# A change to a kernel

A Trainium2 kernel in raw Bass. Each change is traced through the code before it is run; then its result is given, and at the end why.

## The inputs

From the reference program:

~~~python
D_MODEL = 2048
BATCH = 1
SEQ = 256
DEPTH = 1
N_Q_HEADS = 16
N_KV_HEADS = 4
Q_GROUP = N_Q_HEADS // N_KV_HEADS
HEAD_DIM = 128
WINDOW = 128
BLOCK = 128
ATTN_WIDTH = N_Q_HEADS * HEAD_DIM
KV_WIDTH = N_KV_HEADS * HEAD_DIM
SSM_WIDTH = D_MODEL // 2
SSM_GROUP = 16
SSM_GROUPS = SSM_WIDTH // SSM_GROUP
SSM_STATE = 64
DT_MIN = 1e-3
DT_MAX = 1e-1
PEER_HEADS = 8
N_KEYS = 128
N_EXPERTS = N_KEYS * N_KEYS
PEER_QDIM = 256
PEER_HALF = PEER_QDIM // 2
PEER_TOPK = 16
PEER_TOKEN_BLOCK = 128
RMS_EPS = 1e-6
IN_WIDTH = ATTN_WIDTH + 2 * KV_WIDTH + SSM_WIDTH + 2 * D_MODEL
IN_SPLITS = (ATTN_WIDTH, ATTN_WIDTH + KV_WIDTH, ATTN_WIDTH + 2 * KV_WIDTH,
             ATTN_WIDTH + 2 * KV_WIDTH + SSM_WIDTH,
             ATTN_WIDTH + 2 * KV_WIDTH + SSM_WIDTH + D_MODEL)
MIX_WIDTH = D_MODEL
ATTN_WIDTH_2 = MIX_WIDTH // 2
REC_WIDTH = MIX_WIDTH - ATTN_WIDTH_2
N_ATTN_HEADS = 8
V_HEAD_DIM = ATTN_WIDTH_2 // N_ATTN_HEADS
QK_NOPE_DIM = 128
QK_ROPE_DIM = 64
Q_BLOCK = 128
def setup_inputs(seed=0):
    out = dict(first_inputs(seed))
    for name, value in second_inputs(seed + 1).items():
        if name != "x":
            out[name + "_2"] = value
    return out
def setup_inputs(seed=0):
    import zlib
    import numpy as np
    out = dict(_drawn_inputs(seed))
    spreads = {}
    factors = {'mix_norm_g': 3.569,
     'q_norm_g': 6.414,
     'k_norm_g': 6.442,
     'attn_sink': 3.943,
     'ssm_a_re': 64.0,
     'q_norm_g_2': 2.703,
     'k_head_norm_g_2': 2.68,
     'b_rgate_2': 6.192,
     'b_igate_2': 2.901,
     'ffn_norm_g_2': 7.547,
     'ssm_b_re': 2.902,
     'ssm_b_im': 2.893,
     'ssm_c_re': 2.805,
     'ssm_c_im': 2.923,
     'ffn_norm_g': 4.398,
     'conv_b_2': 3.257,
     'attn_out_norm_g_2': 2.903,
     'rec_out_norm_g_2': 2.909}
    for name, (base, spread) in spreads.items():
        noise = np.random.default_rng([zlib.crc32(name.encode()), seed]).standard_normal(out[name].shape)
        drawn = base * np.exp(spread * noise) if base else spread * noise
        out[name] = __import__('jax').numpy.asarray(drawn.astype(out[name].dtype))
    for name, factor in factors.items():
        out[name] = (out[name] * factor).astype(out[name].dtype)
    return out
~~~

## The kernel

This version passes the check below. Parts that the changes do not touch are left out, as marked.

~~~python
from contextlib import ExitStack
import numpy as np
import concourse.bass as bass
from concourse import mybir
F32 = mybir.dt.float32
I32 = mybir.dt.int32
U32 = mybir.dt.uint32
ALU = mybir.AluOpType
ACT = mybir.ActivationFunctionType
AX = mybir.AxisListType.X
ds = bass.ds
P = 128
T = 256
NT = T // P
# ... lines 15 to 27 left out
PAIRS = 4
NKEY, TOPK, PH = 128, 16, 8
UNITS = NT * PH
TOK_G = P // TOPK
GRP = P // TOK_G
RING = 8
GATHERS = 2 * UNITS * TOPK
DENSE = 32
SKIP = 32768
Q_LORA, KV_LORA, ROPE, NH2 = 512, 256, 64, 8
NOPE = 128
QKD = NOPE + ROPE
W_C = Q_LORA + KV_LORA + ROPE
REC = 1024
CONV = 4
LRU_C = 8.0
ROPE_THETA = 10000.0
PI_A, PI_B = 6.28125, 0.0019340515136718750
PI_C = float(2 * np.pi - PI_A - PI_B)
R_U, R_QKV, R_GATE, R_GLU, R_AO, R_WO, R_PQ = 0, 1, 4, 8, 10, 12, 14
R_IN2, R_MID, R_WO2, R_PQ2 = 16, 19, 20, 22
B_U, B_QKV, B_GLU, B_AO, B_WO, B_PQ = 0, 1, 8, 12, 14, 16
B_IN2, B_UQ, B_WO2, B_PQ2 = 20, 23, 27, 31
BC = 128
CHUNKS = 2 * PH
QUERY_SLOTS = (0, 1, 2, 3, 6, 7)
MORE_USES = (1, 1, 1, 1, -2, -2, 0, 0)
def uses(b, r):
    return r + MORE_USES[b] if isinstance(r, int) and r >= R_IN2 else r
def query_slot(i, r_pq):
    b = QUERY_SLOTS[i % 6]
    return b, uses(b, r_pq) + i // 6
class Steps:
    def __init__(self, eng, sem):
        self.eng, self.sem, self.n = eng, sem, 0
    def add(self, ins):
        ins.then_inc(self.sem, 1)
        self.n += 1
        return self.n
    def wait(self, upto=None):
        upto = self.n if upto is None else upto
        if upto:
            self.eng.wait_ge(self.sem, upto)
    def link(self, ins):
        self.add(ins)
        self.wait()
    def clear(self):
        self.wait()
        self.eng.sem_clear(self.sem)
        self.n = 0
def down_place(u, k):
    return TOPK + (u - 1) * 2 * TOPK + 2 * k + 1 if u else k
def up_place(u, g):
    return TOPK + u * 2 * TOPK + 2 * g if u < UNITS - 1 else GATHERS - TOPK + g
def quarter_at(n):
# ... lines 83 to 93 stand in the diff
    return min(max(n - FIRST_UP, 0) * 4 // 3, 4 * DENSE)
def two_blocks(nc, a, out):
    ctx = ExitStack()
    with ctx:
        def sb(name, cols, dt=F32):
            return ctx.enter_context(nc.sbuf_tensor(name, [P, cols], dt))
        def sem(name):
            return ctx.enter_context(nc.semaphore(name))
        wring = sb("wring", SLOTS * SLOT)
        big = sb("big", SLOTS * SLOT)
        xs = sb("xs", NT * D)
        hs = sb("hs", NT * D)
        ht = sb("ht", KD * T)
        sc = sb("sc", 7168)
        cn = sb("cn", 912)
        wslot = wring[:, :].rearrange("p (s c) -> p s c", s=SLOTS)
        gslot = big[:, :].rearrange("p (s c) -> p s c", s=SLOTS)
        x = xs[:, :].rearrange("p (t c) -> p t c", t=NT)
        h = hs[:, :].rearrange("p (t c) -> p t c", t=NT)
        hT = ht[:, :].rearrange("p (k n) -> p k n", k=KD)
        uT = hs[:, 0:2048].rearrange("p (k n) -> p k n", k=SSM_K)
        yT = hs[:, 2048:4096].rearrange("p (k n) -> p k n", k=SSM_K)
        proj = big[:, 0:14336].rearrange("p (t c) -> p t c", t=NT)
        C_K, C_V, C_GA, C_GB = 2048, 2560, 3072, 5120
        ident = cn[:, 0:128]
        iota_t = cn[:, 128:384]
        mask_b = cn[:, 384:386]
        mask_c = cn[:, 416:544]
        quarter = cn[:, 544:546]
        nslope = cn[:, 546:562]
        sink = cn[:, 562:578]
        nsink = cn[:, 578:594]
        ssm_d = cn[:, 594:602]
        stat = cn[:, 602:634]
        iota16 = cn[:, 128:144]
        ones_c = cn[:, 636:637]
        par = cn[:, 640:752]
        tok_mod = cn[:, 752:760]
        tok_div = cn[:, 760:776]
        col_mask = cn[:, 776:904].rearrange("p (r c) -> p r c", r=4)
        row_a = cn[:, 904:912]
        psum = [ctx.enter_context(nc.psum_tensor(f"bank{i}", [P, 512], F32)) for i in range(8)]
        dense_bank = psum[0:4]
        tb = psum[4:6]
        mb = psum[6:8]
        x_loaded = sem("x_loaded")
        small_loaded = sem("small_loaded")
        wfull = [sem(f"wfull{b}") for b in range(SLOTS)]
        wused = [sem(f"wused{b}") for b in range(SLOTS)]
        pair_evac = [sem(f"pair_evac{g}") for g in range(2)]
        consts_ready = sem("consts_ready")
        gain_loaded = sem("gain_loaded")
        msq_ready = sem("msq_ready")
        rms_ready = sem("rms_ready")
        h_ready = sem("h_ready")
# ... lines 149 to 220 left out
        sel_ready = sem("selections_ready")
        hot_ready = sem("one_hots_ready")
        hot_mm = sem("dense_gates_multiplied")
        gate_copied = sem("dense_gates_copied")
        gate_done = sem("dense_gates_done")
        gate_evac = sem("dense_gates_evacuated")
# ... lines 227 to 268 left out
        def cut(base, sizes):
            at, res = base, []
# ... lines 271 to 324 left out
        w_blocks = sub(rBL).rearrange("p (b g c) -> p b g c", b=2, g=GRP)
# ... lines 326 to 471 left out
        def _(pool):
# ... lines 473 to 478 left out
            st.add(pool.affine_select(out=ident, in_=ident, compare_op=ALU.not_equal, fill=1.0, base=0,
                                      pattern=[[-1, P]], channel_multiplier=1))
            st.link(pool.iota(iota_t, pattern=[[1, T]], base=0, channel_multiplier=0,
# ... lines 482 to 502 left out
            st.link(pool.iota(dist, pattern=[[P, NT], [-1, T]], base=0, channel_multiplier=1,
# ... lines 504 to 506 left out
            for sign in (1, -1):
                st.link(pool.affine_select(out=dist, in_=dist, compare_op=ALU.is_ge, fill=HUGE, base=WINDOW,
                                           pattern=[[-sign * P, NT], [sign, T]], channel_multiplier=-sign))
            pool.sem_inc(dist_ready, 1)
            def slot_free(layer, m):
# ... lines 512 to 518 left out
                if m < TOPK:
                    pool.wait_ge(dots_done, layer * UNITS * TOPK + m + 1)
                elif m >= GATHERS - TOPK:
                    pool.wait_ge(up_used, layer * UNITS * GRP + m - (GATHERS - TOPK) + (UNITS - 1) * GRP + 1)
                elif (m - TOPK) % 2 == 0:
                    pool.wait_ge(up_used, layer * UNITS * GRP + (m - TOPK) // 2 + 1)
                else:
                    pool.wait_ge(dots_done, layer * UNITS * TOPK + TOPK + (m - TOPK) // 2 + 1)
# ... lines 527 to 532 left out
            def popularity_constants(layer):
# ... lines 534 to 536 left out
                st.link(pool.iota(chan, pattern=[[0, 1]], base=0, channel_multiplier=1,
                                  allow_small_or_imprecise_dtypes=True))
                st.link(pool.affine_select(out=below, in_=below, compare_op=ALU.is_gt, fill=0.0, base=0,
                                           pattern=[[-1, P]], channel_multiplier=1))
                pool.sem_inc(pop_const, 1)
            def gathers(layer, down, up):
                base = layer * UNITS
                for u in range(UNITS + 1):
                    for k in range(TOPK):
                        if u:
                            if k == 0:
                                pool.wait_ge(stage_t_ready, base + u)
                            i = (u - 1) * GRP + k
                            fetch(layer, up_place(u - 1, k), up, u_idx[:, i:i + 1])
                        if u < UNITS:
                            if k == 0:
                                pool.wait_ge(stage_ready, base + u + 1)
                            i = u * TOPK + k
# ... lines 555 to 565 left out
            for lo in (0, 2 * P):
                st.link(pool.affine_select(out=causal[:, lo:lo + P], in_=causal[:, lo:lo + P], compare_op=ALU.is_ge,
                                           fill=-HUGE, base=0, pattern=[[-1, P]], channel_multiplier=1))
# ... lines 569 to 572 left out
        def _(pe):
# ... lines 574 to 775 left out
            def turn_early(n):
                pe.wait_ge(spread_ready, n + 1)
                pe.matmul(tb[0][:, 256:256 + GRP], sub(rCA)[:, 0:P], tok_div, start=True, stop=True).then_inc(turned, 1)
            def query_chunk(layer, r_pq, b_pq, i):
# ... lines 780 to 782 left out
                for part in range(4):
# ... lines 784 to 791 left out
                        turn_keys(layer, part)
                    elif part == 0:
                        key_scores(layer, b_pq, i - 1)
                    elif (i, part) == (6, 1):
                        pe.wait_ge(keys_evac, 4 * layer + 4)
                        pe.wait_ge(pop_const, layer + 1)
                        sum_squares(layer, 0)
                    elif (i, part) == (8, 2):
                        sum_squares(layer, 1)
                    elif (i, part) == (9, 1):
                        turn_sums(layer)
                    elif (i, part) == (9, 3):
                        list_product(layer)
                    elif i in (11, 13) and part == 2:
                        turn_early(layer * UNITS + i // 2 - 5)
            def peer_scores(layer, r_pq, b_pq):
                transpose_tiles(h, h_ready, 2 + 4 * layer)
                pe.wait_ge(tb_evac, batches[0])
                for i in range(CHUNKS):
                    query_chunk(layer, r_pq, b_pq, i)
                key_scores(layer, b_pq, CHUNKS - 1)
                pe.wait_ge(sk_evac, CHUNKS * (layer + 1))
            def down_quarter(layer, i):
                r, part = divmod(i, 4)
                bank = dense_out[r // 2 % 2]
                if part == 0:
                    pe.wait_ge(sdn_full[r % 2], 16 * (layer * (DENSE // 2) + r // 2 + 1))
                    if r % 2 == 0 and r >= 4:
                        pe.wait_ge(dd_evac, layer * (DENSE // 2) + r // 2 - 1)
                for k in range(4 * part, 4 * part + 4):
                    mm = pe.matmul(bank[:, (r % 2) * T:(r % 2 + 1) * T], sdn[:, r % 2, k * P:(k + 1) * P], hT[:, k, :],
                                   start=(k == 0), stop=(k == KD - 1), skip_group_check=True)
                if part == 3:
                    mm.then_inc(sdn_used, 1)
            def up_part(layer, i):
                c, r = divmod(i, DENSE)
                m = i // 4
                if i == 0:
                    pe.wait_ge(dd_evac, (layer + 1) * (DENSE // 2))
                    pe.wait_ge(gate_evac, (layer + 1) * GRP)
                if r == 0 and c:
                    pe.wait_ge(du_evac, 8 * layer + 2 * c)
                if r % 4 == 0:
                    pe.wait_ge(sup_full[m % 2], 64 * (layer * (DENSE // 2) + m // 2 + 1))
                for t in range(NT):
                    mm = pe.matmul(dense_out[t][:, :], dense_w[:, r, t * P:(t + 1) * P], sup[:, m % 2, r % 4, :],
                                   start=(r == 0), stop=(r == DENSE - 1))
                if r % 4 == 3:
                    mm.then_inc(sup_used, 1)
            def turn_indices(n):
                pe.wait_ge(spread_ready, n + 1)
                pe.matmul(turn_bank[:, 0:GRP], sub(rCA)[:, 0:P], tok_div, start=True, stop=True).then_inc(turned, 1)
            def turn_weights(n):
                pe.wait_ge(wrep_ready, n + 1)
                pe.matmul(turn_bank[:, GRP:2 * GRP], sub(rWR), tok_div, start=True, stop=True).then_inc(v_done, 1)
# ... lines 847 to 853 stand in the diff
            def dense_gates(layer, hb):
                n, bank = layer * NT * GATE_N + hb, dense_out[hb // 2 % 2]
                pe.wait_ge(hot_ready, 2 * n + 2)
                if hb == 0:
                    pe.wait_ge(dd_evac, (layer + 1) * (DENSE // 2))
                if hb % GATE_N == 0:
                    pe.wait_ge(sel_ready, 2 * (layer * NT + hb // GATE_N + 1))
                if hb % 2 == 0 and n >= 4:
                    pe.wait_ge(gate_copied, n // 2 - 1)
                for j in range(GATE_T):
                    q, col = j % 4, (hb % 2 * 2 + j // 4) * P
                    mm = pe.matmul(bank[32 * q:32 * q + 32, col:col + P], hot_a[:, j, :], hot_b[:, j, :], start=True,
                                   stop=True, skip_group_check=True)
                mm.then_inc(hot_mm, 1)
            def turn_gates(layer, b):
                n = layer * GRP + b
# ... lines 870 to 877 stand in the diff
            def row_sums(layer, u, g):
                m, j = up_place(u, g), g // 4
                if g == 0:
                    pe.wait_ge(stat_ready, layer * UNITS + u + 1)
                if u == PH and g % 4 == 0:
                    pe.wait_ge(acc_used, 32 * layer + 4 * (j + 1))
                pe.wait_ge(row_full[m % RING], 16 * (layer * (GATHERS // RING) + m // RING + 1))
                for q in range(4):
                    mm = pe.matmul(acc_bank[j][32 * q:32 * q + 32, :], w_blocks[:, u % 2, g, :],
                                   gslot[:, m % RING, q * 512:(q + 1) * 512], start=(u % PH == 0 and g % 4 == 0),
                                   stop=(u % PH == PH - 1 and g % 4 == 3), skip_group_check=True)
# ... lines 889 to 899 stand in the diff
                        if u and g == 0:
                            turn_weights(base + u - 1)
                        if gate_batch_at(n - 1) is not None and gate_batch_at(n - 1) % 2:
                            turn_gates(layer, gate_batch_at(n - 1) // 2)
                        if gate_batch_at(n) is not None:
# ... lines 905 to 912 stand in the diff
                            down_quarter(layer, i)
                        for i in range(up_part_at(n), up_part_at(n + 1)):
                            up_part(layer, i)
            peer_scores(0, R_PQ, B_PQ)
            expert_products(0)
            def lru_gates():
                pe.wait_ge(gates_loaded, 32)
                pe.wait_ge(xc_ready, 1)
                for hh in range(NH2):
                    if hh >= 2:
                        pe.wait_ge(gate_act, 2 * (hh - 1))
                    for g in range(2):
                        mm = pe.matmul(mb[hh % 2][:, g * T:(g + 1) * T], w_gates[:, g, hh, :], xcT[:, hh, :],
                                       start=(g == 0), stop=True, skip_group_check=True)
                    mm.then_inc(gate_mm, 1)
            pe.wait_ge(par_loaded, 16 * 7)
            pe.transpose(mb[0][:, 0:80], par_rows, ident[0:80, 0:80]).then_inc(par_t, 1)
            transpose_tiles(h, h_ready, 4)
            pe.wait_ge(tb_evac, batches[0])
            for b in range(SLOTS):
                dense_slot(b, R_IN2, hT, 2 * B_IN2, w_cols=512 if b < 4 else W_C - 512)
            for b in range(SLOTS):
                dense_slot_T(b, R_IN2 + 1, hT, 2 * (B_IN2 + 1))
            for b in range(SLOTS):
                if b == 4:
                    lru_gates()
                dense_slot_T(b, R_IN2 + 2, hT, 2 * (B_IN2 + 2))
            pe.wait_ge(c_ready, 1)
            for t in range(NT):
                for n_tr, lo in ((4, 0), (2, 4)):
                    n = batches[0]
                    pe.wait_ge(tb_evac, n - 1)
                    for j in range(n_tr):
                        tr = pe.transpose(tb[n % 2][:, j * P:(j + 1) * P],
                                          c2[:, t, (lo + j) * P:(lo + j + 1) * P], ident)
                    tr.then_inc(tb_filled, 1)
                    batches[0] += 1
            pe.wait_ge(tb_evac, batches[0])
            for b in range(7):
                pair = b % 2
                pe.wait_ge(pair_evac[pair], 2 * (B_UQ + b // 2))
                pe.wait_ge(wfull[b], 16 * (uses(b, R_MID) + 1))
                lo, kt = (0, 4) if b < 3 else (4, 2)
                for k in range(kt):
                    for t in range(NT):
                        mm = pe.matmul(dense_bank[2 * pair + t][:, :], cT[:, lo + k, t * P:(t + 1) * P],
                                       wslot[:, b, k * 512:(k + 1) * 512], start=(k == 0), stop=(k == kt - 1))
                mm.then_inc(wused[b], 1)
            pe.sem_inc(wused[7], 1)
            def branch_sums(sq, n):
                pe.wait_ge(sq_ready, n)
                for t in range(NT):
                    for k in range(8):
                        mm = pe.matmul(mb[0][:, t:t + 1], k3(sq)[:, k, t * P:(t + 1) * P], ones_c,
                                       start=(k == 0), stop=(k == 7), skip_group_check=True)
# ... lines 968 to 1018 left out
        def _(act):
# ... lines 1020 to 1111 left out
                act.activation(v_sb, proj[:, :, ds(j * HD + C_V, HD)], ACT.Copy).then_inc(qk_copied, 1)
                act.wait_ge(qk_msq, j + 1)
                act.activation(sm[:, 10:20], sm[:, 0:10], ACT.Sqrt).then_inc(qk_rms, 1)
                for t in range(NT):
                    act.wait_ge(qk_t, j * 3 + t + 1)
                    act.activation(qkT[:, 0:GQ, t * P:(t + 1) * P], q_bank[t][:, :].rearrange("p (j n) -> p j n", j=GQ),
                                   ACT.Copy).then_inc(qk_tevac, 1)
                act.wait_ge(qk_t, j * 3 + 3)
                act.activation(qkT[:, GQ, :], k_bank[:, 0:T], ACT.Copy).then_inc(qk_tevac, 1)
                def exps(u):
                    nmax = nmax_u[u % NB]
                    act.wait_ge(nmax_ready, j * UA + u + 3)
                    act.activation(prob[:, u % NB, :], prob[:, u % NB, :], ACT.Exp, bias=nmax,
                                   accum_out=sum_u[u % NB]).then_inc(p_exp, 1)
                    act.activation(sink_u[u % NB], sink[:, ds(j * GQ + u % GQ, 1)], ACT.Exp,
                                   bias=nmax).then_inc(p_exp, 1)
                exps(0)
                for u in range(UA):
                    if u + 1 < UA:
                        exps(u + 1)
                    act.wait_ge(pt_done, j * UA + u + 1)
                    act.wait_ge(o_done, j * UA + u + 1)
                    act.activation(probT[:, u % 2].rearrange("p k n -> p (k n)"),
                                   pt_bank[:, 0:T], ACT.Copy).then_inc(pt_evac, 1)
                act.wait_ge(wused[4 * g + 3], r + 1)
                act.wait_ge(glu_used, used)
                for t in range(NT):
                    act.activation(glu_sg[:, t, :], dense_bank[2 + t][:, :], ACT.Sigmoid).then_inc(pair_evac[1], 1)
            with act.Fori(0, NKV // 2) as i:
                for g in range(2):
                    attention_head(i * 2 + g, g, i + R_GLU, i * 4 + g * 2 + 2)
            gate_sigmoid(C_GA)
            evac_tiles()
            def peer_soft(u, b):
                act.wait_ge(topk_v, u + 1)
                act.activation(sub(rGT)[:, b * TOPK:(b + 1) * TOPK], sub(rTP)[:, b * TOPK:(b + 1) * TOPK], ACT.Exp,
                               bias=sub(rSS)[:, b:b + 1], accum_out=sub(rSS)[:, 2 + b:3 + b]).then_inc(topk_e, 1)
            def peer_head(layer, g, keys, r_pq, gain_after):
                act.wait_ge(x_ready, gain_after)
                act.dma_start(gain, g.partition_broadcast(P)).then_inc(gain_loaded, 16)
                for s in range(2):
                    act.dma_start(key_n[:, :, s, :], keys[s].rearrange("h k d -> k h d")).then_inc(keys_loaded, 16)
                norm_rms(1 + 2 * layer)
                evac_tiles()
                for n in range(4):
                    act.wait_ge(keys_t, 4 * layer + n + 1)
                    act.activation(keyT[n // 2][:, n % 2 * 4:n % 2 * 4 + 4, :].rearrange("p j c -> p (j c)"),
                                   tb[n % 2][:, :], ACT.Copy).then_inc(keys_evac, 1)
                for i in range(CHUNKS):
                    b, r = query_slot(i, r_pq)
                    act.wait_ge(wused[b], r + 1)
                    if i >= 3:
                        act.wait_ge(sk_done, CHUNKS * layer + i - 2)
                    act.activation(pqT[:, i % 3, :], dense_bank[i % 4][:, 0:T], ACT.Copy).then_inc(
                        pair_evac[i % 4 // 2], 1)
# ... lines 1167 to 1175 stand in the diff
                               ACT.Gelu).then_inc(dd_evac, 1)
            def second_one_hots(layer, hb):
                n = layer * NT * GATE_N + hb
                t, c = hb // GATE_N, hb % GATE_N * GATE_T
                if hb % GATE_N == 0:
                    act.wait_ge(sel_ready, 2 * (layer * NT + t + 1))
                if n:
                    act.wait_ge(hot_mm, n)
                i2, gate, minus = ([row[:, c + i:c + i + 1] for i in range(GATE_T)]
                                   for row in (selT[:, t, 1], selT[:, t, 2], tok_sel[:, t, 0]))
                for i in range(GATE_T):
                    ins = act.activation(hot_b[:, i, :], iota_t[:, 0:P], ACT.Abs, scale=-1.0, bias=i2[i])
                st.link(ins)
                for i in range(GATE_T):
                    ins = act.activation(hot_b[:, i, :], hot_b[:, i, :], ACT.Relu, scale=minus[i], bias=gate[i])
                ins.then_inc(hot_ready, 1)
            def copy_gates(layer, b):
                n = layer * GRP + b
                act.wait_ge(hot_mm, 2 * n + 2)
                if n:
                    act.wait_ge(gate_done, n)
                act.activation(gate_sb, dense_out[b % 2][:, :], ACT.Copy).then_inc(gate_copied, 1)
            def row_gelu(n, b):
                act.wait_ge(dots_done, (n + 1) * TOPK)
                act.activation(sub(rGE)[:, b * TOPK:(b + 1) * TOPK], sub(rAC)[:, b * TOPK:(b + 1) * TOPK],
                               ACT.Gelu).then_inc(gelu_ready, 1)
            def peer_units(layer):
# ... lines 1203 to 1210 stand in the diff
                        if gate_batch_at(n) is not None and gate_batch_at(n) % 2:
                            copy_gates(layer, gate_batch_at(n) // 2)
                        if gate_batch_at(n + 1) is not None:
                            second_one_hots(layer, gate_batch_at(n + 1))
                    row_gelu(base + u, u % 2)
            peer_head(0, a["ffn_norm_g"][0], (a["peer_sub_keys_1"][0], a["peer_sub_keys_2"][0]), R_PQ, 8)
            peer_units(0)
            act.wait_ge(x_ready, 16)
            act.dma_start(gain, a["mix_norm_g_2"][0].partition_broadcast(P)).then_inc(gain_loaded, 16)
            rows = 0
            for name in ("conv_w_2", "conv_b_2", "b_rgate_2", "b_igate_2", "lru_lambda_2", "attn_out_norm_g_2",
                         "rec_out_norm_g_2"):
                src = (a[name][0].rearrange("j (k p) -> (j k) p", p=P) if name == "conv_w_2"
                       else a[name][0].rearrange("(k p) -> k p", p=P))
                n = src.shape[0]
                act.dma_start(par_rows[rows:rows + n, :], src).then_inc(par_loaded, 16)
                rows += n
            for dst, name in ((g_cq, "q_norm_g_2"), (g_ckv, "kv_norm_g_2"), (g_qh, "q_head_norm_g_2"),
                              (g_kh, "k_head_norm_g_2")):
                act.dma_start(dst, a[name][0].partition_broadcast(P)).then_inc(rope_loaded, 16)
            act.dma_start(pos_i, a["positions_2"][0].rearrange("(t p) -> p t", p=P),
                          allow_slow_non_contiguous=True).then_inc(rope_loaded, 16)
            norm_rms(2)
            evac_tiles()
            for g, name in enumerate(("w_rgate_2", "w_igate_2")):
                act.dma_start(w_gates[:, g], a[name][0].rearrange("h i j -> i h j")).then_inc(gates_loaded, 16)
            act.wait_ge(ang_ready, 1)
            act.activation(trig, ang, ACT.Sin, scale=TWO_PI_BELOW).then_inc(trig_ready, 1)
            act.wait_ge(par_ready, 1)
            act.activation(lp[:, 0:8], lam, ACT.Abs).then_inc(lam_act, 1)
            act.wait_ge(lam_act, 1)
            act.activation(lp[:, 8:16], lp[:, 0:8], ACT.Exp, scale=-1.0).then_inc(lam_act, 1)
            for g in range(2):
                n = 512 if g == 0 else W_C - 512
                dense_evac(R_IN2, g, c2, g * 512, n)
            act.wait_ge(c_msq, 1)
            act.activation(stat[:, 20:24], stat[:, 16:20], ACT.Sqrt).then_inc(c_rms, 1)
            def evac_T(r, g, dst):
                act.wait_ge(wused[4 * g + 3], uses(4 * g + 3, r) + 1)
                for c in range(2):
                    act.activation(dst[:, 4 * g + 2 * c:4 * g + 2 * c + 2, :],
                                   dense_bank[2 * g + c][:, :].rearrange("p (k n) -> p k n", k=2),
                                   ACT.Copy).then_inc(pair_evac[g], 1)
            evac_T(R_IN2 + 1, 0, xrT)
            evac_T(R_IN2 + 1, 1, xrT)
            evac_T(R_IN2 + 2, 0, ygT)
            for hh in range(NH2):
                act.wait_ge(gate_mm, hh + 1)
                for g, (dst, bias) in enumerate(((rr_g, b_rg), (ii_g, b_ig))):
                    act.activation(k3(dst)[:, hh, :], mb[hh % 2][:, g * T:(g + 1) * T], ACT.Sigmoid,
                                   bias=bias[:, hh:hh + 1]).then_inc(gate_act, 1)
            act.wait_ge(lam_dve, 1)
            act.wait_ge(gate_act, 16)
            for hh in range(NH2):
                act.activation(k3(th_g)[:, hh, :], k3(rr_g)[:, hh, :], ACT.Tanh,
# ... lines 1266 to 1337 left out
        def _(v):
# ... lines 1339 to 1473 left out
            st.add(v.tensor_reduce(row_a, ident.rearrange("p (i k) -> p i k", k=TOPK), AX, ALU.add))
# ... lines 1475 to 1608 left out
            def choose_pairs(u):
                val, cand = sub(rV), sub(rCA)
                b = u % 2
                c3 = cand.rearrange("p (a b) -> p a b", a=TOPK)
                st.link(v.tensor_tensor(c3, val[:, 0:16].unsqueeze(2).broadcast_to([P, 16, 16]),
                                        val[:, 16:32].unsqueeze(1).broadcast_to([P, 16, 16]), ALU.add))
                top = sub(rTP)[:, b * TOPK:(b + 1) * TOPK]
# ... lines 1616 to 1622 left out
            def decode(unit, u):
                b, t, hd = u % 2, u // PH, u % PH
                iu, p2, pos = usub(rIU), usub(rP2), usub(rPU)
                cols = slice(hd * TOPK, (hd + 1) * TOPK)
                mine = slice(u * TOPK, (u + 1) * TOPK)
# ... lines 1628 to 1631 left out
                for s in range(2):
                    hot = sub((rW2, rCB)[s]).rearrange("p (a b) -> p a b", a=TOPK)
# ... lines 1634 to 1641 left out
                match = sc[:, rW2[0]:rCA[1]].rearrange("p (k r) -> p k r", k=TOPK)
                st.link(v.tensor_tensor(match, tok_sel[:, t, 0, cols].unsqueeze(2).broadcast_to([P, TOPK, DENSE]),
                                        dense_keys.unsqueeze(1).broadcast_to([P, TOPK, DENSE]), ALU.is_equal))
# ... lines 1645 to 1647 left out
                v.tensor_tensor(sub(rCA)[:, 0:P].rearrange("p (i k) -> p i k", i=TOK_G),
                                sub(rIM).unsqueeze(1).broadcast_to([P, TOK_G, TOPK]),
                                tok_mod.unsqueeze(2).broadcast_to([P, TOK_G, TOPK]),
                                ALU.mult).then_inc(spread_ready, 1)
                v.wait_ge(topk_e, unit + 1)
                st.link(v.reciprocal(sub(rSS)[:, 4 + b:5 + b], sub(rSS)[:, 2 + b:3 + b]))
                gate = tok_sel[:, t, 2, cols]
                st.link(v.tensor_scalar(gate, sub(rGT)[:, b * TOPK:(b + 1) * TOPK], sub(rSS)[:, 4 + b:5 + b], None,
                                        ALU.mult))
                st.link(v.tensor_scalar(sub(rFL), sub(rFL), -1.0, 1.0, ALU.mult, ALU.add))
                st.link(v.tensor_tensor(gate_m[:, mine], sub(rFL), gate, ALU.mult))
            def collect(unit, u):
                v.wait_ge(turned, unit + 1)
                rows = tb[0][:, 256:256 + GRP] if u < 2 else turn_bank[:, 0:GRP]
                v.tensor_copy(u_idx[:, u * GRP:(u + 1) * GRP], rows).then_inc(stage_t_ready, 1)
            def row_dot(layer, u, k):
                m, n = down_place(u, k), (layer * UNITS + u) * TOPK + k
                if n:
                    v.wait_ge(dots_done, n)
                v.wait_ge(row_full[m % RING], 16 * (layer * (GATHERS // RING) + m // RING + 1))
                i = u % 2 * TOPK + k
                v.tensor_tensor_reduce(dot_out, gslot[:, m % RING, :], h[:, u // PH, :], 1.0, 0.0, ALU.mult, ALU.add,
                                       sub(rAC)[:, i:i + 1]).then_inc(dots_done, 1)
            def spread_weights(n, u):
                b = u % 2
                v.wait_ge(gelu_ready, n + 1)
                st.link(v.tensor_tensor(sub(rWT), gate_m[:, u * TOPK:(u + 1) * TOPK],
                                        sub(rGE)[:, b * TOPK:(b + 1) * TOPK], ALU.mult))
                v.tensor_tensor(sub(rWR).rearrange("p (i k) -> p i k", i=TOK_G),
                                sub(rWT).unsqueeze(1).broadcast_to([P, TOK_G, TOPK]),
                                tok_mod.unsqueeze(2).broadcast_to([P, TOK_G, TOPK]),
                                ALU.mult).then_inc(wrep_ready, 1)
            def weight_blocks(n, u):
                if n >= 2:
                    v.wait_ge(up_used, (n - 1) * GRP)
                v.wait_ge(v_done, n + 1)
                v.tensor_tensor(
                    w_blocks[:, u % 2].rearrange("p (q r) c -> p q r c", q=4),
                    turn_bank[:, GRP:2 * GRP].rearrange("p (q r) -> p q r", q=4).unsqueeze(3)
                    .broadcast_to([P, 4, 4, 32]),
                    col_mask.unsqueeze(1).broadcast_to([P, 4, 4, 32]), ALU.mult).then_inc(stat_ready, 1)
            def add_row_sums(layer, t, j):
                rows = slice(32 * j, 32 * j + 32)
                v.wait_ge(up_used, (layer * UNITS + t * PH + PH - 1) * GRP + 4 * j + 4)
                for q in range(4):
                    xc = x[rows, t, q * 512:(q + 1) * 512]
                    v.tensor_tensor(xc, acc_bank[j][32 * q:32 * q + 32, :], xc, ALU.add).then_inc(acc_used, 1)
                v.wait_ge(acc_used, 4 * (layer * 8 + t * 4 + j + 1))
                v.sem_inc(x_rows, 4)
            def add_dense(layer, c):
                v.wait_ge(sup_used, layer * DENSE + (c + 1) * (DENSE // 4))
                for t in range(NT):
                    xc = x[:, t, c * 512:(c + 1) * 512]
                    v.tensor_tensor(xc, dense_out[t][:, :], xc, ALU.add).then_inc(du_evac, 1)
                v.wait_ge(du_evac, 8 * layer + 2 * c + 2)
                v.sem_inc(x_dense, 2)
            def take_selections(layer, t):
                v.wait_ge(sel_done, layer * NT + t + 1)
                v.tensor_scalar(tok_sel[:, t, 0, :], gate_bank[:, 2 * P:3 * P], -1.0, None, ALU.mult).then_inc(sel_ready, 1)
                v.tensor_copy(selT[:, t].rearrange("p a n -> p (a n)"), gate_bank[:, 0:3 * P]).then_inc(sel_ready, 1)
# ... lines 1708 to 1713 stand in the diff
                                dense_keys.unsqueeze(1).broadcast_to([P, GATE_T, DENSE]),
                                ALU.is_equal).then_inc(hot_ready, 1)
            def take_gates(layer, b):
                v.wait_ge(gate_done, layer * GRP + b + 1)
                if b == 0:
                    v.wait_ge(dd_evac, (layer + 1) * (DENSE // 2))
                w = dense_w[:, :, b * 16:(b + 1) * 16].rearrange("p r n -> p n r")
                v.tensor_tensor(w, gate_bank[:, 0:16 * DENSE].rearrange("p (n r) -> p n r", r=DENSE), w,
                                ALU.mult).then_inc(gate_evac, 1)
            def peer_units(layer):
                base = layer * UNITS
                v.wait_ge(h_ready, 4 * (layer + 1))
                choose_keys(layer, 0, 0)
                square_scores(layer, 0)
                square_scores(layer, 1)
                rank_keys(layer)
                choose_keys(layer, 0, 1)
                list_keys(layer)
                choose_pairs(0)
                decode(base, 0)
                for s in range(2):
                    choose_keys(layer, 1, s)
                collect(base, 0)
                choose_pairs(1)
                decode(base + 1, 1)
                for u in range(UNITS + 1):
                    for k in range(TOPK):
                        n = u * TOPK + k
                        if u < UNITS:
# ... lines 1743 to 1760 stand in the diff
                        if gate_batch_at(n + 1) is not None:
                            first_one_hots(layer, gate_batch_at(n + 1))
                        if u in (PH, UNITS) and k % 4 == 0 and k:
                            add_row_sums(layer, u // PH - 1, k // 4 - 1)
                        if u == PH + 1 and k == 0:
                            add_row_sums(layer, 0, 3)
                        for c in range(4):
                            if up_part_at(n - 1) < DENSE * (c + 1) <= up_part_at(n):
                                add_dense(layer, c)
                    if u < UNITS:
                        spread_weights(base + u, u)
                    st.clear()
                add_row_sums(layer, 1, 3)
                v.wait_ge(x_rows, 32 * (layer + 1))
                v.wait_ge(x_dense, 8 * (layer + 1))
            norm(1)
            peer_units(0)
            v.sem_inc(x_ready, 8)
            norm(2)
            v.wait_ge(rope_loaded, 16 * 5)
            v.wait_ge(inv_ready, 1)
            st.link(v.tensor_copy(pos_f, pos_i))
            a0, a1, n0 = ang[:, 0], ang[:, 1], rnd[:, 0]
            for t in range(NT):
                st.add(v.tensor_scalar(a0[:, t, :], inv_freq, pos_f[:, t:t + 1], None, ALU.mult))
            st.wait()
            st.link(v.tensor_scalar(n0, a0, float(1 / (2 * np.pi)), None, ALU.mult))
            st.link(v.tensor_scalar(n0, n0, ROUND, -ROUND, ALU.add, ALU.add))
            for part in (PI_A, PI_B, PI_C):
                st.link(v.scalar_tensor_tensor(a0, n0, -part, a0, ALU.mult, ALU.add))
            st.link(v.tensor_scalar(a0, a0, float(1 / (2 * np.pi)), None, ALU.mult))
            st.link(v.tensor_scalar(a1, a0, 0.25, None, ALU.add))
            st.link(v.tensor_scalar(rnd, ang, ROUND, -ROUND, ALU.add, ALU.add))
            v.tensor_tensor(ang, ang, rnd, ALU.subtract).then_inc(ang_ready, 1)
            v.wait_ge(par_t, 1)
            v.tensor_copy(par[:, 0:80], mb[0][:, 0:80]).then_inc(par_ready, 1)
            v.wait_ge(lam_act, 2)
            e_, z_ = lp[:, 8:16], lp[:, 16:24]
            st.link(v.tensor_scalar(z_, e_, 2.0, None, ALU.add))
            st.link(v.reciprocal(z_, z_))
            st.link(v.tensor_tensor(z_, z_, e_, ALU.mult))
            st.link(v.tensor_tensor(lp[:, 0:8], z_, z_, ALU.mult))
            st.link(v.tensor_scalar(neg_c, lp[:, 0:8], 1 / 17, 1 / 15, ALU.mult, ALU.add))
            for odd in (13, 11, 9, 7, 5, 3, 1):
                st.link(v.tensor_tensor(neg_c, neg_c, lp[:, 0:8], ALU.mult))
                st.link(v.tensor_scalar(neg_c, neg_c, 1 / odd, None, ALU.add))
            st.link(v.scalar_tensor_tensor(neg_c, neg_c, 2.0, z_, ALU.mult, ALU.mult))
            st.link(v.tensor_scalar(e_, lam, -1.0, 0.0, ALU.mult, ALU.max))
            st.link(v.tensor_tensor(neg_c, neg_c, e_, ALU.add))
            v.tensor_scalar(neg_c, neg_c, -LRU_C, None, ALU.mult).then_inc(lam_dve, 1)
            for g in range(2):
                v.wait_ge(pair_evac[g], 2 * B_IN2 + 2)
            junk = big[:, 12928:13440]
            for t in range(NT):
# ... lines 1815 to 1992 left out
~~~

## The check

Each version is built for the chip and then run in the instruction-level simulator with its race detector on. The run must end, and the outputs must be finite and agree with the reference within bounds. A version can fail by a data race, a semaphore race, a deadlock, NaN or inf, wrong values, a read of memory that it has not written, or a refusal by the build. The simulator fills memory that was never written with NaN and refuses most reads of bytes that still belong to an earlier tile. The race detector takes semaphore waits and drains, with what follows from them, as order. Queue order serves between TensorE's matmuls and transposes, except in the row-tile case below; on another engine it does not order a compute instruction's write after an earlier compute instruction's read, whatever the distance. It also counts as data races, when nothing orders them, two engines on one PSUM bank and 32-partition quadrant, reads included; two matmuls from different row tiles of one tiling mode into one bank and quadrant; and two Pool instructions in which different Q7 cores both read or both write the same 16 partitions, the cores being counted from each operand's start partition. A wait on an engine's compute instruction covers its earlier compute instructions. Most reads of SBUF or PSUM bytes last written under another tensor's name are refused, padding included.

## Change 1, to the kernel above

~~~diff
--- before.py
+++ after.py
@@ -83,11 +83,11 @@
     return min(4 + max(n - TOPK, 0) * 3 // 2, 4 * DENSE)
 def turned_at(n):
     u, g = divmod(n, GRP)
-    return 2 * u + 2 + g // 8 if u and g % 8 == 7 and 2 * u + 2 + g // 8 < UNITS else None
+    return 2 * u + g // 8 if u and g % 8 == 7 and 2 * u + g // 8 < UNITS else None
 GATE_T = 8
 GATE_N = P // GATE_T
-GATE_AT = {101 + 2 * i: i for i in range(GATE_N)} | {133 + 2 * i: GATE_N + i for i in range(GATE_N)}
-FIRST_UP = 165
+GATE_AT = {101 + 2 * i: i for i in range(GATE_N)} | {136 + 2 * i: GATE_N + i for i in range(GATE_N)}
+FIRST_UP = 169
 def gate_batch_at(n):
     return GATE_AT.get(n)
 def up_part_at(n):
@@ -847,7 +847,7 @@
             def turn_selections(layer, t):
                 pe.wait_ge(stage_t_ready, layer * UNITS + (t + 1) * PH)
                 if t:
-                    pe.wait_ge(gate_evac, layer * GRP + 4)
+                    pe.wait_ge(gate_evac, layer * GRP + GRP // 2)
                 for j in range(3):
                     tr = pe.transpose(gate_bank[:, j * P:(j + 1) * P], tok_sel[:, t, j, :], ident)
                 tr.then_inc(sel_done, 1)
@@ -870,8 +870,6 @@
                 pe.wait_ge(gate_copied, n + 1)
                 if n:
                     pe.wait_ge(gate_evac, n)
-                if b == 4:
-                    pe.wait_ge(sel_ready, 2 * (layer * NT + 2))
                 for j in range(4):
                     tr = pe.transpose(gate_bank[:, j * P:(j + 1) * P], gate_sb[:, j * P:(j + 1) * P], ident)
                 tr.then_inc(gate_done, 1)
@@ -889,11 +887,9 @@
                 mm.then_inc(up_used, 1)
             def expert_products(layer):
                 base = layer * UNITS
-                turn_indices(base + 2)
                 pe.wait_ge(stage_t_ready, base + 2)
                 for i in range(quarter_at(0)):
                     down_quarter(layer, i)
-                turn_indices(base + 3)
                 for u in range(UNITS + 1):
                     for g in range(GRP):
                         n = u * GRP + g
@@ -905,8 +901,8 @@
                             dense_gates(layer, gate_batch_at(n))
                         if turned_at(n) is not None:
                             turn_indices(base + turned_at(n))
-                        if n in (84, 118):
-                            turn_selections(layer, int(n == 118))
+                        if n in (84, 134):
+                            turn_selections(layer, int(n == 134))
                         if u:
                             row_sums(layer, u - 1, g)
                         for i in range(quarter_at(n), quarter_at(n + 1)):
@@ -1167,9 +1163,8 @@
                     act.wait_ge(sk_done, CHUNKS * layer + i + 1)
                     act.activation(score_of[:, :, i % PH, i // PH, :],
                                    mb[i % 2][:, 0:T].rearrange("p (t c) -> p t c", t=NT), ACT.Copy).then_inc(sk_evac, 1)
-                    if i in (9, 10, 12):
-                        u = {9: 0, 10: 1, 12: 2}[i]
-                        peer_soft(layer * UNITS + u, u % 2)
+                    if i in (9, 10):
+                        peer_soft(layer * UNITS + i - 9, i - 9)
             def dense_gelu(layer, p):
                 act.wait_ge(sdn_used, layer * DENSE + 2 * p + 2)
                 act.activation(dense_w[:, 2 * p:2 * p + 2, :].rearrange("p r n -> p (r n)"), dense_out[p % 2][:, :],
@@ -1203,8 +1198,8 @@
                 base = layer * UNITS
                 for u in range(UNITS):
                     for k in range(TOPK):
-                        n, ahead = u * TOPK + k, 2 * u + 2 + k // 8
-                        if k % 8 == 4 and 3 <= ahead < UNITS:
+                        n, ahead = u * TOPK + k, 2 * u + k // 8
+                        if k % 8 == 4 and u and ahead < UNITS:
                             peer_soft(base + ahead, ahead % 2)
                         for p in range(max(quarter_at(n - 2), 0) // 8, max(quarter_at(n - 1), 0) // 8):
                             dense_gelu(layer, p)
@@ -1708,6 +1703,8 @@
             def first_one_hots(layer, hb):
                 n = layer * NT * GATE_N + hb
                 t, c = hb // GATE_N, hb % GATE_N * GATE_T
+                if hb % GATE_N == 0:
+                    v.wait_ge(sel_ready, 2 * (layer * NT + t + 1))
                 if n:
                     v.wait_ge(hot_mm, n)
                 v.tensor_tensor(hot_a, selT[:, t, 0, c:c + GATE_T].unsqueeze(2).broadcast_to([P, GATE_T, DENSE]),
@@ -1743,18 +1740,20 @@
                             row_dot(layer, u, k)
                         if u and k == 0:
                             weight_blocks(base + u - 1, u - 1)
-                        ahead, part = 2 * u + 2 + k // 8, k % 8
-                        if part == 4 and ahead - 1 < UNITS:
+                        ahead, part = 2 * u + k // 8, k % 8
+                        if n == 4:
+                            collect(base + 1, 1)
+                        if part == 4 and 3 <= ahead <= UNITS:
                             collect(base + ahead - 1, ahead - 1)
-                        if ahead < UNITS:
+                        if u and ahead < UNITS:
                             if part in (0, 2):
                                 choose_keys(layer, ahead, part // 2)
                             elif part == 4:
                                 choose_pairs(ahead)
                             elif part == 6:
                                 decode(base + ahead, ahead)
-                        if n in (85, 119):
-                            take_selections(layer, int(n == 119))
+                        if n in (85, 135):
+                            take_selections(layer, int(n == 135))
                         hb = gate_batch_at(n - 2)
                         if hb is not None and hb % (16 // GATE_T) == 16 // GATE_T - 1:
                             take_gates(layer, hb // (16 // GATE_T))
~~~

### Trace

1. Hunks in order.
- `turned_at`: the unit turned at (u, g) drops by two. `GATE_AT` second half moves to 136 + 2i, and `FIRST_UP` to 169.
- `turn_selections`: for t = 1 the `gate_evac` wait goes from +4 to + GRP // 2.
- `turn_gates`: the `sel_ready` wait at b == 4 is gone.
- `expert_products`: the two prologue `turn_indices` are gone, and the second selection turn moves from 118 to 134.
- `peer_head`: the `peer_soft` for unit 2 is gone. In ACT `peer_units`, `ahead` is two lower and needs u.
- `first_one_hots`: a `sel_ready` wait is added.
- Vector `peer_units`: `ahead` is two lower, `collect(base + 1, 1)` sits at n == 4, and `take_selections` moves to 135.

2. Does every unit get turned once, in order? TOK_G = 8, GRP = 16, UNITS = 16. `turn_early` gives 0 and 1 (i = 11, 13: i // 2 - 5). `turned_at` gives n = 23 → 2, n = 31 → 3, a middle n = 71 → 8, and n = 119 → 14, n = 127 → 15; u = 8 gives 16, refused by `< UNITS`. That is 16 increments of `turned` per layer, so `pe.wait_ge(spread_ready, n + 1)` and `v.wait_ge(turned, unit + 1)` keep their counts.

3. Vector side. Units 0 and 1 are decoded before the loop. At u = 1, k = 0, 2, 4, 6 serve unit 2 and k = 8 to 14 serve unit 3; at u = 7 units 14 and 15, decode(15) at n = 126. `collect`: 0 before the loop, 1 at n = 4, 2 at n = 28 (ahead 3), 3 at n = 36, and 15 at n = 132 (ahead 16). No duplicate: at n = 20 ahead is 2, which `3 <= ahead` excludes. ACT: `peer_soft` 0, 1 in `peer_head`, then 2 at n = 20 up to 15 at n = 124. `topk_e` counts agree.

4. Are units ready before use? Pool at u = 2 waits `stage_t_ready` base + 2, given at vector n = 4, and `stage_ready` base + 3, presumably from decode(2) at n = 22 (that increment is left out). Neither needs a row of unit 2, whose dots start at n = 32. `gate_m` of unit 2 is written at n = 22 and read by `spread_weights` after n = 47. No circle.

5. Can `choose_pairs` overwrite rCA while PE still reads it? `collect(ahead - 1)` waits `turned` immediately before `choose_pairs(ahead)` in the same k. For ahead = 2 the collect was at n = 4, which comes earlier still. The choose_keys, collect, choose_pairs, decode order is kept for ahead ≥ 3. PE's read of rCA is finished before every rewrite.

6. turn_bank: vector reads against PE writes. PE n = 23 waits `spread_ready` 3, from decode(2) at vector 22, which follows `weight_blocks(0)` at 16. PE n = 31 waits decode(3) at 30, after collect(2) at 28. `turn_weights(1)` at n = 32 waits `wrep_ready`, after everything of u = 1; `weight_blocks` waits `v_done` and collect(3) follows it. n = 39 waits decode(4) at 38, after collect(3) at 36. At the end, `turn_weights(8)` at n = 144 waits work later than collect(15). Reads and writes of the bank alternate under waits throughout.

7. The removed prologue turns also held PE back from early bank writes. What remains is `pe.wait_ge(stage_t_ready, base + 2)`, met by collect(1), the last vector read of tb[0]; waiting on it covers earlier vector reads. Could it hang? collect(1) is at vector n = 4 and needs row dots 0 to 4, which need only unit 0's down gathers, and `turned` 2 from chunk 13, already issued. `turn_bank` is now first written at n = 16, later than before. No hang follows.

8. ACT and PE around the new positions. ACT n = 20 waits `choose_pairs(2)` at vector 20, which needs PE only up to `turn_weights(0)` at 16. Vector 28 waits PE 23, which waits vector 22, which waits ACT 20. New work lies in u = 7: ACT 116 waits vector 116; that needs `turned` 14 from PE 111. Vector 117's `take_gates` needs PE 116 and ACT 115. PE 119 runs `dense_gates(9)` on vector 118 and ACT 118, then turns 14. Vector 124 needs PE 119. Every edge points to a smaller or equal n with matching order inside it.

9. Selections. t = 0 at n = 84 waits collect(7), vector n = 68. t = 1 at n = 134 waits collect(15), vector 132, which needs PE 127. It also waits `gate_evac` 8: hb 15 at 131, copy at ACT 131, `turn_gates(7)` at PE 132, `take_gates(7)` at vector 133. All eight first-half batches have then left gate_bank, so the overwrite is safe. Vector up to 133 needs `up_used` only for rows PE summed by 131 (`add_row_sums(layer, 0, 0)` at 132) and ring slots that rows up to g = 1 free. No deadlock.

10. Does dropping the b == 4 wait let `turn_gates` write gate_bank under `take_selections(1)`? The first turn after the selection is b = 8 at n = 139. `dense_gates(16)` at n = 136 has `if hb % GATE_N == 0: pe.wait_ge(sel_ready, ...)` for 4, both vector reads included. PE passes that first; the removed wait has a substitute.

11. `first_one_hots(16)` is at vector n = 135, in the same iteration as `take_selections(1)`. The Trainium skill says the DRAIN does not make a same-engine read-after-write safe on VectorE. The added `v.wait_ge(sel_ready, 2 * (layer * NT + t + 1))` waits for both writes, and they precede it in the loop body, so it cannot block. hb = 0 at vector 100 waits 2, given at 85. ACT's `second_one_hots(16)` at n = 135 waits 4 too.

12. Second-half pipeline: hb 16 at 136, hb 31 at 166; odd hb turned at 139 … 167, taken at vector 140 … 168. Keys do not collide (101 … 131 odd, 136 … 166 even). hb 16 needs `gate_copied` 7, an ACT event before 131.

13. Tail: `up_part_at(170)` = 1, so part 0 runs at PE n = 169 and waits `gate_evac` 16, given at vector 168. That chain also covers ACT's reads of dense_out. 128 parts are reached at n = 265; `add_dense` fires at 193, 217, 241, 265, all below 272.

14. Left out: where hot_a, hot_b, selT and sup lie in `sc`, and the waits of their loads. Selection of units 12 to 15 now runs up to n = 126, reading scores up to n = 122, beside one-hots that start at 100. Before, units 14 and 15 already overlapped them, but that does not settle units 12 and 13. No printed line shows an alias.

15. Weighing: no printed line leads to a failure. The riskiest new access is the read of selT at vector 135 straight after its write, closed by the added `sel_ready` wait; next is gate_bank's reuse at 134, closed by `gate_evac` + 8. The forecast is a pass, with doubt left on unseen buffer overlaps.

Verdict before the run: it passes the check (chance of passing: 80 in 100).

### Result

The version passed the check. It also gave the right result on a Trainium2 chip.

## Why change 1 passed

A near version failed with a data race:

~~~text
RaceCondition: Single-core race (core 0)
READ(sc) without proper synchronization with prior op WRITE(sc) which is DVE instruction #2192, but this READ is only synchronized with DVE instructions through #2188.
Prior Instruction I-23844 : DVE TensorCopy out=[dt.float32@sc_set+3176:[[7168, 128], [1, 384]]] in=[dt.float32@bank7_set:[[512, 128], [1, 384]]]  update:S[selections_ready]++1
Current Instruction I-23846 : DVE TensorTensor wait:S[dense_gates_multiplied]>=16 out=[dt.float32@wring_set+9216:[[16384, 128], [1, 256]]] in=[dt.float32@sc_set+3176:[[7168, 128], [1, 8], [0, 32]], dt.float32@sc_set+7053:[[7168, 128], [0, 8], [1, 32]]] op=AluOpType.is_equal  update:S[one_hots_ready]++1
~~~

From that version to this one:

~~~diff
--- before.py
+++ after.py
@@ -1704,4 +1704,6 @@
                 n = layer * NT * GATE_N + hb
                 t, c = hb // GATE_N, hb % GATE_N * GATE_T
+                if hb % GATE_N == 0:
+                    v.wait_ge(sel_ready, 2 * (layer * NT + t + 1))
                 if n:
                     v.wait_ge(hot_mm, n)
~~~

The most fragile point is vector iteration n = 135. `take_selections(layer, int(n == 135))` writes `selT[:, t]`. In the same iteration `first_one_hots(layer, gate_batch_at(n + 1))` reads it, because `136 + 2 * i` gives batch 16 at 136. No other vector wait between the two covers the write. `hot_mm` >= 16 counts TensorE work that depends on vector work only up to batch 15, built at n = 130.

The near version fails on this pair: TensorCopy I-23844, DVE #2192, with `selections_ready` ++1, then TensorTensor I-23846 reading the same `sc_set+3176`, ordered only through #2188. The differing lines, `if hb % GATE_N == 0:` and `v.wait_ge(sel_ready, 2 * (layer * NT + t + 1))`, hold the read until `sel_ready` reaches 4 in layer 0. All four increments come earlier on the same queue, so the wait cannot hang.

The kernel before the change had no such wait. It wrote at 119 and read at 132, and `row_dot`'s `v.wait_ge(dots_done, n)` from 121 on waits for a dot issued after the write, which covers it. Batch 0, written at 85 and read at 100, has the same cover.

The rule is in the message, and the VectorE page agrees: its DRAIN does not make a same-engine read-after-write safe.

The trace in hindsight. Step 11 decided it: it found write and read both at n = 135, cited the VectorE page and named the added wait; the near run confirms that pair. Step 14 is false for hot_a, hot_b and sup in "where hot_a, hot_b, selT and sup lie in `sc`": the message places hot_a at `wring_set+9216`, and hot_b and sup are slices of `wring` too; selT does lie in `sc`, with `selT[:, 1]` at `sc_set+3176`. The other counts hold on recount: batch 31 at 166, first up part at 169, `add_dense` at 193, 217, 241 and 265. Step 14's doubt about units 12 and 13 beside the one-hots rested on left-out lines; the pass settles it for the simulator, and the separate chip run gave the right result. Step 4 took the `stage_ready` increment on presumption. Step 8's "only up to `turn_weights(0)` at 16" leaves out `row_sums(layer, 0, 0)` of the same PE iteration: dot 20 reads row 25, which is fetched after row 24, and row 24 reuses the ring slot of row 16, which that sum reads; the conclusion that nothing hangs stands.

To carry over. When a schedule change brings a VectorE write and its VectorE read into one loop iteration, check whether a semaphore wait covering the write still stands between them; waits in the iterations that used to separate them may have been the only cover.
